# A change to a kernel

A Trainium2 kernel in Tile. Each change is traced through the code before it is run; then its result is given, and at the end why.

## The inputs

From the reference program:

~~~python
D_MODEL = 2048
BATCH = 1
SEQ = 1024
DEPTH = 1
F32 = jnp.float32
HEAD_DIM = 64
GROUP_WIDTH = D_MODEL // 4
D_MIX = 4 * GROUP_WIDTH
CONV_WIDTH = 3
RWKV_HEADS = GROUP_WIDTH // HEAD_DIM
RWKV_DECAY_RANK = 96
RWKV_A_RANK = 96
RWKV_GATE_RANK = 128
RWKV_GN_EPS = 64e-5
ATT_HEADS = GROUP_WIDTH // HEAD_DIM
ATT_KV_HEADS = max(1, ATT_HEADS // 4)
WINDOW = 128
ATT_BLOCK = 128
N_BUCKETS = 32
NEG_INF = -1e30
S5_CH = 16
S5_GROUPS = GROUP_WIDTH // S5_CH
S5_STATE = 64
N_EXPERT_GROUPS = 4
EXPERTS_PER_GROUP = 8
N_EXPERTS = N_EXPERT_GROUPS * EXPERTS_PER_GROUP
TOP_K = 2
D_EXPERT = D_MODEL // 4
MOE_BLOCK = 128
ALPHA = (2 * DEPTH) ** 0.25
BETA = (8 * DEPTH) ** -0.25
LN_EPS = 1e-5
RW_OFF = 3 * GROUP_WIDTH
RW_COLS = 3 * GROUP_WIDTH + RWKV_DECAY_RANK + RWKV_A_RANK + RWKV_GATE_RANK
ATT_OFF = RW_OFF + RW_COLS
ATT_Q = ATT_HEADS * HEAD_DIM
ATT_KV = ATT_KV_HEADS * HEAD_DIM
S5_OFF = ATT_OFF + ATT_Q + 2 * ATT_KV
N_IN = S5_OFF + GROUP_WIDTH
~~~

The reference program's inputs, by name, type and shape:

~~~text
x: float32 [1, 1024, 2048]
c: float32 [1, 2048]
w_ada: float32 [1, 2048, 12288]
b_ada: float32 [1, 12288]
ln_g: float32 [1, 2, 2048]
ln_b: float32 [1, 2, 2048]
w_in: float32 [1, 2048, 4672]
w_out: float32 [1, 2048, 2048]
conv_w: float32 [1, 3, 512]
rwkv_mu: float32 [1, 1856]
rwkv_w0: float32 [1, 512]
rwkv_w2: float32 [1, 96, 512]
rwkv_a0: float32 [1, 512]
rwkv_a2: float32 [1, 96, 512]
rwkv_g2: float32 [1, 128, 512]
rwkv_kk: float32 [1, 512]
rwkv_ka: float32 [1, 512]
rwkv_rk: float32 [1, 8, 64]
rwkv_gn_g: float32 [1, 512]
rwkv_gn_b: float32 [1, 512]
attn_sinks: float32 [1, 8]
rel_bias: float32 [32, 8]
s5_lambda_re: float32 [1, 32, 64]
s5_lambda_im: float32 [1, 32, 64]
s5_log_dt: float32 [1, 32]
s5_b_re: float32 [1, 32, 64, 16]
s5_b_im: float32 [1, 32, 64, 16]
s5_c_re: float32 [1, 32, 16, 64]
s5_c_im: float32 [1, 32, 16, 64]
s5_d: float32 [1, 32, 16]
s5_glu_w: float32 [1, 512, 512]
s5_glu_b: float32 [1, 512]
router_group_w: float32 [1, 2048, 4]
router_group_b: float32 [1, 4]
router_expert_w: float32 [1, 2048, 32]
router_expert_b: float32 [1, 32]
moe_w1: float32 [1, 32, 2048, 512]
moe_w3: float32 [1, 32, 2048, 512]
moe_w2: float32 [1, 32, 512, 2048]
~~~

## The kernel

This version passes the check below. Parts that the changes do not touch are left out, as marked.

~~~python
import math
import numpy as np
import concourse.bass as bass
import concourse.tile as tile
from concourse import mybir
from concourse.bass import ds
F32 = mybir.dt.float32
F32R = mybir.dt.float32r
I32 = mybir.dt.int32
AF = mybir.ActivationFunctionType
ALU = mybir.AluOpType
AX = mybir.AxisListType
PSUM = bass.MemoryType.PSUM
DRAM = bass.MemoryType.DRAM
D = 2048
S = 1024
HT = 512
KT = D // 128
ALPHA = 2.0 ** 0.25
LN_EPS = 1e-5
CDEC = math.exp(-0.5)
NCH = HT // 64
NEG = -1e30
NE, NOV = 32, 15
NB = NE + NOV
BIG = 1 << 16
TWO_PI = 2 * math.pi
MAGIC = 12582912.0
def _top(v, bits):
    i = np.float32(v).view(np.uint32) & np.uint32((0xFFFFFFFF << (24 - bits)) & 0xFFFFFFFF)
    return float(np.uint32(i).view(np.float32))
# ... lines 32 to 39 left out
    def rkv(i):
        return [("rkv"[j] + str(i), RW + 512 * j + 128 * i, 128) for j in range(3)]
    def conv(i):
        return [("bch"[j] + str(i), 512 * j + 128 * i, 128) for j in range(3)]
# ... lines 44 to 53 left out
GROUPS = _groups()
def _perm():
    idx = []
    for g in GROUPS:
        for _, c0, w in g:
            for c in (c0 if isinstance(c0, tuple) else (c0,)):
                idx.append((c, w // 2 if isinstance(c0, tuple) else w))
    return idx
VEC = {}
def _vec_rows():
    rows = []
    def add(name, src, parts):
        VEC[name] = len(rows)
        for a, n in parts:
            rows.append((src, a, n))
# ... lines 69 to 76 left out
VROWS = _vec_rows()
NV = len(VROWS)
# ... lines 79 to 111 left out
def _pack(d):
    at, cols, n = {}, [], 0
    for k, v in d.items():
        v = np.asarray(v, np.float32).reshape(128, -1)
        at[k] = (n, v.shape[1])
        cols.append(v)
        n += v.shape[1]
    return at, np.ascontiguousarray(np.concatenate(cols, 1))
_PER, _MIX, OH = _consts()
PER_AT, PER = _pack(_PER)
MIX_AT, MIX = _pack(_MIX)
class K:
    def __init__(s, tc, io):
        s.tc, s.nc, s.io = tc, tc.nc, io
        s.psb = {}
        s.psum = None
    def ps(s, tag, shape=(128, 512)):
        return s.psum.tile(list(shape), F32, name=tag, tag=tag, bufs=s.psb[tag])
    def t2(s, n=512, dt=F32):
        return s.M.tile([128, n], dt, name="t2", tag="t2", bufs=s.n2)
    def t4(s, n=1024):
        return s.M.tile([128, n], F32, name="t4", tag="t4", bufs=s.n4)
    def t8(s, n=2048):
        return s.M.tile([128, n], F32, name="t8", tag="t8", bufs=s.n8)
    def land(s):
        return s.LP.tile([128, 576], F32, name="land", tag="land", bufs=s.nland)
    def vc(s, name, i=0):
        j = VEC[name] + i
        return s.vecs[:, j:j + 1]
    def ln_stats(s, pool, x, tag):
        nc = s.nc
        st = pool.tile([128, 4, 6], F32, name="st" + tag, tag="st" + tag, bufs=2)
        for i in range(4):
            nc.vector.bn_stats(st[:, i], x[:, 512 * i:512 * i + 512])
        mv = pool.tile([128, 2], F32, name="mv" + tag, tag="mv" + tag, bufs=4)
        nc.vector.bn_aggr(mv, st)
        nc.vector.tensor_scalar(mv[:, 1:2], mv[:, 1:2], LN_EPS, None, op0=ALU.add)
        nc.scalar.activation(mv[:, 1:2], mv[:, 1:2], AF.Sqrt)
        nc.vector.reciprocal(mv[:, 1:2], mv[:, 1:2])
        return mv
    def norm(s, pool, out, x, tag):
        mv = s.ln_stats(pool, x, tag)
        s.nc.vector.tensor_scalar(out, x, mv[:, 0:1], mv[:, 1:2], op0=ALU.subtract, op1=ALU.mult)
    def run(s, out):
        tc, nc, io = s.tc, s.nc, s.io
        dr = s.dram = s.pool("dram", space=DRAM)
        s.hB_d = dr.tile([KT, 128, HT], F32, name="hB_d")
        s.yT_d = dr.tile([KT, 128, S], F32, name="yT_d")
        s.u_d = dr.tile([S, 512], F32, name="u_d")
        s.mod_d = dr.tile([4, D], F32, name="mod_d")
        s.F_d = dr.tile([8, 384], F32, name="F_d")
        s.F2_d = dr.tile([128, 8, 384], F32, name="F2_d")
        s.s5_tab = dr.tile([8, 128, 7, 4, 128], F32, name="s5_tab")
        s.r_d = dr.tile([S, D], F32, name="r_d")
        s.x1_d = dr.tile([S, D], F32, name="x1_d")
        s.h2_d = dr.tile([S, D], F32, name="h2_d")
        s.list_d = dr.tile([128 * NB, 4], F32, name="list_d")
        s.y_d = dr.tile([2 * S, D], F32, name="y_d")
        cp = s.cp = s.pool("const")
        s.per = cp.tile([128, PER.shape[1]], F32, name="per")
        nc.sync.dma_start(s.per, io["per"])
        s.vecs = cp.tile([128, NV], F32, name="vecs")
        nc.sync.dma_start(s.vecs, io["vecs"])
        s.c = {k: s.per[:, a:a + n] for k, (a, n) in PER_AT.items()}
        s.L = cp.tile([128, 8, 36], F32, name="logits")
        wp = s.W = tc.tile_pool(name="W", bufs=1)
# ... lines 178 to 182 left out
    def pool(s, name, **kw):
        return s.stack.enter_context(s.tc.tile_pool(name=name, bufs=1, **kw))
    def wload(s, src, width, k2):
        nc = s.nc
        with s.tc.high_priority(offset=s.prio):
            raw = s.W.tile([128, 2, 512], F32, name="wraw", tag="wraw", bufs=3)
            nc.sync.dma_start(raw[:, :, 0:width], src[256 * k2:256 * k2 + 256].rearrange("(k p) n -> p k n", p=128))
            hi = s.W.tile([128, 2, 512], F32R, name="whi", tag="whi", bufs=2)
            lo = s.W.tile([128, 2, 512], F32R, name="wlo", tag="wlo", bufs=2)
            nc.scalar.copy(hi[:, :, 0:width], raw[:, :, 0:width])
            nc.vector.tensor_sub(lo[:, :, 0:width], raw[:, :, 0:width], hi[:, :, 0:width].bitcast(F32))
        return hi, lo
    prio = 400
    def xsplit(s, src):
        nc = s.nc
        hh = s.W.tile([128, HT], F32R, name="hh", tag="hh", bufs=KT)
        hl = s.W.tile([128, HT], F32R, name="hl", tag="hl", bufs=KT)
        nc.scalar.copy(hh, src)
        nc.vector.tensor_sub(hl, src, hh.bitcast(F32))
        return hh, hl
    def mm3(s, out, a, b, start, stop):
        mm = s.nc.tensor.matmul
        mm(out, a[0], b[0], start=start, stop=False)
        mm(out, a[0], b[1], start=False, stop=False)
        mm(out, a[1], b[0], start=False, stop=stop)
# ... lines 208 to 212 left out
        src = s.io["w_in"][:, c0:c0 + width]
# ... lines 214 to 241 left out
    def token_tile(s, P, i):
        nc = s.nc
        x = P.tile([128, D], F32, name="x", tag="x", bufs=2)
        nc.sync.dma_start(x, s.io["x"][128 * i:128 * i + 128])
        s.norm(P, x, x, "x")
        return x
    def startup(s, P):
        nc, io, c = s.nc, s.io, s.c
        cs = s.cp.tile([128, KT], F32, name="cs")
        s.cs = cs
        nc.scalar.activation(cs, s.vecs[:, VEC["c"]:VEC["c"] + KT], AF.Silu)
        s.scp = s.cp.tile([128, KT], F32, name="scp")
        s.shc = s.cp.tile([128, KT], F32, name="shc")
        xs = [P.tile([128, HT], F32, name="xn", tag="xn", bufs=KT) for _ in range(KT)]
# ... lines 256 to 258 left out
                pt = s.ps("tp")
                for y in range(4):
                    nc.tensor.transpose(pt[:, 128 * y:128 * y + 128], x[:, 128 * (4 * q + y):128 * (4 * q + y) + 128], c["ident"])
# ... lines 262 to 268 left out
        for k2 in range(KT // 2):
            accm = []
            for j in range(2):
                a = P.tile([128, 256], F32, name="acm", tag="acm", bufs=2)
                for q in range(2):
                    w = P.tile([128, 8, 256], F32, name="wa", tag="wa", bufs=5)
# ... lines 275 to 282 left out
            pm = s.ps("tp")
# ... lines 284 to 290 left out
            for kk in range(2):
                k = 2 * k2 + kk
                raw = s.W.tile([128, 1024], F32, name="wraw", tag="wraw", bufs=3)
                nc.sync.dma_start(raw[:, 0:wd], io["w_in"][128 * k:128 * k + 128, 0:wd])
                hi = s.W.tile([128, 1024], F32R, name="whi", tag="whi", bufs=2)
                lo = s.W.tile([128, 1024], F32R, name="wlo", tag="wlo", bufs=2)
# ... lines 297 to 318 left out
                nc.tensor.transpose(pt[:, 128 * y:128 * y + 128], x[:, 128 * k:128 * k + 128], c["ident"])
# ... lines 320 to 323 left out
    def load_half(s, src, col0):
        r = []
        for k2 in range(KT // 2):
            raw = s.W.tile([128, 2, 512], F32, name="wraw", tag="wraw", bufs=3)
            s.nc.sync.dma_start(raw, src[2 * k2:2 * k2 + 2, :, col0:col0 + HT].rearrange("k p t -> p k t"))
            for kk in range(2):
                r.append(s.xsplit(raw[:, kk]))
        return r
    def mod_row(s, ci):
# ... lines 333 to 349 left out
        one = 0.0 if ci // 4 == 1 else 1.0
        nc.vector.scalar_tensor_tensor(b[0:1, 0:512], pm[0:1], one, b[0:1, 0:512], op0=ALU.add, op1=ALU.add)
        nc.sync.dma_start(s.mod_d[ci // 4:ci // 4 + 1, 512 * (ci % 4):512 * (ci % 4) + 512], b[0:1, 0:512])
    def emit(s, tile_, half, ap):
        s.nc.sync.dma_start(s.yT_d[tile_, :, HT * half:HT * half + HT], ap)
    def shift(s, t, idx, n, out, half):
        nc = s.nc
        nc.vector.tensor_copy(t[:n, 63:64], s.carry[:n, idx:idx + 1])
        if half == 0:
            nc.vector.tensor_copy(s.carry[:n, idx:idx + 1], t[:n, 575:576])
        d = s.t2()
        nc.vector.tensor_sub(d[:n, 0:HT], t[:n, 63:575], t[:n, 64:576])
        nc.vector.scalar_tensor_tensor(out, d[:n, 0:HT], s.vc("mu", idx)[:n], t[:n, 64:576], op0=ALU.mult, op1=ALU.add)
    def rw_lora(s, half, res):
        nc = s.nc
        s.lo = [s.LO.tile([128, HT], F32, name=f"lo{i}", tag=f"lo{i}", bufs=1) for i in range(3)]
        for i, (nm, n) in enumerate((("lw", 96), ("la", 96), ("lg", 128))):
            s.shift(res[nm], 12 + i, n, s.lo[i][:n], half)
        nc.scalar.activation(s.lo[0][:96], s.lo[0][:96], AF.Tanh)
        nc.scalar.activation(s.lo[2], s.lo[2], AF.Sigmoid)
    def rwkv(s, half, hp, res):
        nc, c, V, E = s.nc, s.c, s.nc.vector, s.nc.gpsimd
        T = lambda: s.t2()[:, 0:HT]
# ... lines 373 to 385 left out
        V.tensor_tensor_scan(cum, s.reset, sig, 0.0, op0=ALU.mult, op1=ALU.add)
# ... lines 387 to 393 left out
        DC = s.LO.tile([128, NCH], F32, name="DC", tag="DC", bufs=2)
# ... lines 395 to 407 left out
        AR = ARf.rearrange("p (a c t) -> p a c t", a=2, t=64)
        BK = BKf.rearrange("p (c a t) -> p c a t", a=2, t=64)
# ... lines 410 to 414 left out
        V.scalar_tensor_tensor(k0, a, 1.0, k0, op0=ALU.add, op1=ALU.mult)
# ... lines 416 to 421 left out
        NA = s.t4().rearrange("p (e x t) -> p e x t", e=2, t=64)
        RB = s.t8().rearrange("p (e x t) -> p e x t", e=2, t=128)
        WV = s.t4().rearrange("p (e x t) -> p e x t", e=2, t=64)
        G = s.t4().rearrange("p (q h t) -> p q h t", h=2, t=128)
# ... lines 426 to 438 left out
        nt_d = s.dram.tile([2 * NCH, 2, 32, 32], F32, name="nt_d", tag="nt_d", bufs=2)
# ... lines 440 to 442 left out
        NT = s.t4().rearrange("p (i t) -> p i t", t=32)
# ... lines 444 to 448 left out
                nc.tensor.transpose(pt[:, x * 128:(x + 1) * 128], BK[:, 4 * g + 2 * (x % 2) + x // 2].rearrange("p a t -> p (a t)"), c["ident"])
# ... lines 450 to 453 left out
                nc.tensor.transpose(pt[:, x * 128:(x + 1) * 128], vp[:, 64 * ch:64 * ch + 128], c["ident"])
            nc.scalar.copy(WV[64:128, :, 4 * g:4 * g + 4], pt[64:128].rearrange("p (e x t) -> p e x t", e=2, t=64))
        pt = s.ps("rwB")
        for q in range(NCH // 2):
            nc.tensor.transpose(pt[:, q * 128:(q + 1) * 128], AR[:, 0, 2 * q:2 * q + 2].rearrange("p c t -> p (c t)"), c["ident"])
# ... lines 459 to 466 left out
        X = s.t2(256).rearrange("p (j t) -> p j t", t=32)
        E.tensor_copy(X.rearrange("p j t -> p (j t)"), c["xinit"])
        E.memset(NT.rearrange("p i t -> p (i t)")[:, 0:1024:33], 1.0)
        for t in range(1, 32):
            tv = s.LO.tile([128, 8, 32], F32, name="tv", tag="tv", bufs=1)[:, :, 0:t + 1]
            V.tensor_tensor(tv, X[:, :, 0:t + 1], NT[:, 0:t + 1, t][:, None, :].to_broadcast([128, 8, t + 1]), op=ALU.mult)
            V.tensor_reduce(X[:, :, t], tv, axis=AX.X, op=ALU.add)
        XN = s.t2(256).rearrange("p (t j) -> p t j", t=32)
        E.tensor_copy(XN, X.rearrange("p j t -> p t j"))
        xt_d = s.dram.tile([2 * NCH, 2, 4, 8, 32], F32, name="xt_d", tag="xt_d", bufs=2)
        xn_d = s.dram.tile([4, 2 * NCH, 2, 32, 8], F32, name="xn_d", tag="xn_d", bufs=2)
# ... lines 478 to 480 left out
        XT = s.t2().rearrange("p (x t) -> p x t", t=64)
# ... lines 482 to 495 left out
        Q = s.t2(256).rearrange("p (x j) -> p x j", j=32)
# ... lines 497 to 506 left out
        XA = s.t4().rearrange("p (e x t) -> p e x t", e=2, t=64)
# ... lines 508 to 516 left out
        PT = s.t2().rearrange("p (c t) -> p c t", t=64)
        R = AR[:, 1]
# ... lines 519 to 528 left out
        py = s.ps("rwA")
# ... lines 530 to 561 left out
        nc, V = s.nc, s.nc.vector
# ... lines 563 to 586 left out
    def at_kv(s, half, res):
        nc = s.nc
        if half:
            nc.vector.tensor_copy(s.kT[:, 0:128], s.kT[:, HT:HT + 128])
            nc.vector.tensor_copy(s.vt[:, 0], s.vt[:, 4])
        nc.vector.tensor_copy(s.kT[:, 128:], res["ak"][:, 64:576])
        pv = s.ps("rwB")
        for b in range(4):
            nc.tensor.transpose(pv[:, b * 128:b * 128 + 128], res["av"][:, 64 + b * 128:64 + b * 128 + 128], s.c["ident"])
        nc.scalar.copy(s.vt[:, 1:5], pv.rearrange("p (b d) -> p b d", b=4))
    def attention(s, half, res):
        nc, c, V = s.nc, s.c, s.nc.vector
        q = [res["q" + str(i)] for i in range(4)]
        bias = s.t8().rearrange("p (h j) -> p h j", h=8)
        nc.sync.dma_start(bias, bass.AP(tensor=s.F2_d.tensor, offset=s.F2_d.offset + 127, ap=[[8 * 384 - 1, 128], [384, 8], [1, 256]]))
        yo = [s.t2()[:, 0:HT] for _ in range(4)]
        for b in range(4):
# ... lines 604 to 618 left out
            sm = s.LO.tile([128, 8, 5], F32, name="sm", tag="sm", bufs=2)
# ... lines 620 to 633 left out
            for kv in range(2):
                for kb in kbs:
                    pt = s.ps("rwB")
                    for h in range(4):
                        nc.tensor.transpose(pt[:, h * 128:h * 128 + 128], Sc[:, 4 * kv + h, kb * 128:kb * 128 + 128], c["ident"])
                    PT = s.t2()[:, 0:512]
# ... lines 640 to 646 left out
        for i in range(4):
            s.emit(8 + i, half, yo[i])
    def s5_exp(s, x, n, P):
        V = s.nc.vector
        s.s5n += 1
        k, r, y = [P.tile([128, n], F32, name=f"e{s.s5n}_{i}") for i in range(3)]
        ki = P.tile([128, n], I32, name=f"e{s.s5n}i")
# ... lines 654 to 662 left out
        V.tensor_scalar(y, y, 1.0, None, op0=ALU.add)
        V.tensor_scalar(ki, k, 127.0, 8388608.0, op0=ALU.add, op1=ALU.mult)
        V.tensor_mul(y, y, ki.bitcast(F32))
        return y
    def s5_params(s, P, keep):
        nc, c, io, V = s.nc, s.c, s.io, s.nc.vector
        s.s5n = 0
        def t(*sh):
            s.s5n += 1
            return P.tile([128, *sh], F32, name=f"p{s.s5n}")
        def kp(*sh):
            s.s5n += 1
            return keep.tile([128, *sh], F32, name=f"kp{s.s5n}")
# ... lines 676 to 740 left out
        V.tensor_scalar(zi, zi, sg, None, op0=ALU.mult)
    def s5_tables(s, gb):
        nc, c, io, V = s.nc, s.c, s.io, s.nc.vector
        E = nc.gpsimd
        gs = slice(4 * gb, 4 * gb + 4)
        T = [s.t2()[:, 0:512].rearrange("p (g q) -> p g q", g=4) for _ in range(7)]
        F = s.t4()[:, 0:960].rearrange("p (g m c) -> p g m c", g=4, c=16)
        W = s.t2()[:, 0:512].rearrange("p (g m c) -> p g m c", g=4, c=16)
        X = s.t2()[:, 0:512].rearrange("p (g m c) -> p g m c", g=4, c=16)
        par = s.t4()[:, 0:512].rearrange("p (a g c) -> p a g c", a=8, c=16)
        b1, b2, c1, c2, bS, bW, cm, w1 = [par[:, i] for i in range(8)]
        for i, nm in enumerate(("s5_b1", "s5_b2", "s5_c1", "s5_c2")):
            nc.sync.dma_start(par[:, i], io[nm][:, gs])
        bc = lambda x: x[:, gs][:, :, None].to_broadcast([128, 4, 16])
        V.tensor_mul(bS, b1, bc(s.zr))
        V.tensor_mul(w1, b2, bc(s.zi))
        V.tensor_add(bS, bS, w1)
        V.tensor_mul(bW, b2, bc(s.zr))
        V.tensor_mul(w1, b1, bc(s.zi))
        V.tensor_sub(bW, bW, w1)
        V.tensor_scalar(cm, c1, c["sgn"], -1.0, op0=ALU.mult, op1=ALU.mult)
        E.memset(F[:, :, 8:], 0.0)
        def prod(out, p1, q1, p2, q2, op):
            for g in range(4):
                pb = lambda p: p[:, :, 4 * gb + g][:, :, None].to_broadcast([128, 8, 16])
                qb = lambda q: q[:, g][:, None, :].to_broadcast([128, 8, 16])
                E.tensor_tensor(out[:, g], pb(p1), qb(q1), op=ALU.mult)
                E.tensor_tensor(X[:, g], pb(p2), qb(q2), op=ALU.mult)
            E.tensor_tensor(out, out, X, op=op)
        prod(F[:, :, 0:8], s.prv, bS, s.piv, bW, ALU.add)
        prod(W, s.prv, bW, s.piv, bS, ALU.subtract)
        for src, k in ((F, 0), (W, 1)):
            pt = s.ps("rwB")
            for x in range(4):
                nc.tensor.transpose(pt[:, x * 128:x * 128 + 128], src[:, x, 0:8].rearrange("p m c -> p (m c)"), c["ident"])
            nc.scalar.copy(T[k], pt.rearrange("p (x q) -> p x q", x=4))
        pt = s.ps("rwB")
        for x in range(4):
            for tau in range(8):
                nc.tensor.matmul(pt[:, x * 128 + tau * 16:x * 128 + tau * 16 + 16], F[:, x, 7 - tau:15 - tau].rearrange("p m c -> p (m c)"),
                                 cm[:, x], start=True, stop=True)
        nc.scalar.copy(T[4], pt.rearrange("p (x q) -> p x q", x=4))
        H = T[2].rearrange("p g (m c) -> p g m c", c=16)
        Hs = T[3].rearrange("p g (m c) -> p g m c", c=16)
# ... lines 785 to 804 left out
    def s5_run(s):
        nc, c, io, V, E = s.nc, s.c, s.io, s.nc.vector, s.nc.gpsimd
        yT = []
        uv = s.u_d.rearrange("(j t) c -> j t c", t=8)
        v4 = lambda p: p.rearrange("p (x q) -> p x q", x=4)
        H2 = lambda: v4(s.t2()[:, 0:512])
        for ct in range(4):
            Y = s.t4().rearrange("p (t c) -> p t c", c=128)
            for gh in range(2):
                gq = 2 * ct + gh
                T = [H2() for _ in range(7)]
                for k in range(7):
                    nc.sync.dma_start(T[k], s.s5_tab[gq, :, k])
                U = s.t2()[:, 0:512].rearrange("p (t c) -> p t c", c=64)
                nc.sync.dma_start(U, uv[:, :, 64 * gq:64 * gq + 64])
                db = s.LO.tile([128, 64], F32, name="db", tag="db", bufs=2)
# ... lines 821 to 827 left out
                for x in range(4):
                    nc.tensor.transpose(pu[:, x * 128:x * 128 + 128], Uc[:, x], c["ident"])
                Ut = H2()
                nc.scalar.copy(Ut, v4(pu))
                p1, p2 = s.ps("rwB"), s.ps("rwB")
                for x in range(4):
# ... lines 834 to 839 left out
                Z = H2()
# ... lines 841 to 846 left out
                V.tensor_mul(Y2[:, :, 1:], Z, T[6])
                py = s.ps("rwA")
                for x in range(4):
                    o = py[:, x * 128:x * 128 + 128]
                    nc.tensor.matmul(o, Ut[:, x], T[4][:, x], start=True, stop=False)
                    nc.tensor.matmul(o, Y1[:, x, 0:128], T[2][:, x], start=False, stop=False)
                    nc.tensor.matmul(o, Y2[:, x, 0:128], T[3][:, x], start=False, stop=True)
                pyv = py.rearrange("p (x t c) -> p x t c", x=4, c=16)
                Yv = Y[:, :, 64 * gh:64 * gh + 64].rearrange("p t (g c) -> p g t c", c=16)
                for x in range(4):
                    V.tensor_add(Yv[:, x], Yv[:, x], pyv[:, x])
            nc.scalar.activation(Y, Y, AF.Gelu_apprx_tanh)
            yt = s.t4().rearrange("p (j t) -> p j t", t=8)
            yT.append(yt)
            for tq in range(2):
                pt = s.ps("rwB")
                for x in range(4):
                    nc.tensor.transpose(pt[:, x * 128:x * 128 + 128], Y[:, 4 * tq + x], c["ident"])
                nc.scalar.copy(yt[:, :, 4 * tq:4 * tq + 4].rearrange("p j x -> p x j"), pt.rearrange("p (x j) -> p x j", x=4))
        yf = [y.rearrange("p j t -> p (j t)") for y in yT]
        for n in range(4):
            gl = s.t2()[:, 0:512].rearrange("p (k n) -> p k n", k=4)
            nc.sync.dma_start(gl, io["s5_glu_w"][:, 128 * n:128 * n + 128].rearrange("(k p) n -> p k n", p=128))
            for half in range(2):
                hs = slice(HT * half, HT * half + HT)
                pg = s.ps("rwA")
                for k in range(4):
# ... lines 874 to 878 left out
    def startup_and_mix(s):
        tc, nc, io = s.tc, s.nc, s.io
        s.gcol = [0]
        for g in GROUPS:
            s.gcol.append(s.gcol[-1] + sum(w for _, _, w in g))
        s.h = {}
        s.nland = 6
        with tc.tile_pool(name="LP", bufs=1, side=s.R) as s.LP:
            with tc.tile_pool(name="start", bufs=1, side=s.R) as P, tc.tile_pool(name="ps0", bufs=1, space=PSUM) as s.psum:
                s.psb = {"acc": 6, "tp": 2}
                res = s.startup(P)
            s.n2, s.n4, s.n8 = 12, 6, 2
            with tc.tile_pool(name="LO", bufs=1, side=s.R) as s.LO:
                mix = s.LO.tile([128, MIX.shape[1]], F32, name="mix")
# ... lines 893 to 895 left out
                with tc.tile_pool(name="s5p", bufs=1, side=s.R) as P5:
                    s.s5_params(P5, s.LO)
                with tc.tile_pool(name="M", bufs=1, side=s.R) as s.M, tc.tile_pool(name="ps1", bufs=1, space=PSUM) as s.psum:
                    s.psb = {"acc": 4, "rwA": 1, "rwB": 2, "rwS": 1}
                    s.mixers(res)
    def mixers(s, res):
        nc, io = s.nc, s.io
        s.reset = s.LO.tile([128, HT], mybir.dt.bfloat16, name="reset")
        nc.gpsimd.memset(s.reset, 1.0)
        nc.gpsimd.memset(s.reset[:, 0:HT:64], 0.0)
        s.lw = []
        for nm, n in (("rwkv_w2", 96), ("rwkv_a2", 96), ("rwkv_g2", 128)):
            t = s.LO.tile([128, 512], F32, name=nm)
            nc.sync.dma_start(t[:n], io[nm])
            s.lw.append(t)
        s.carry = s.LO.tile([128, 15], F32, name="carry")
        nc.gpsimd.memset(s.carry, 0.0)
        s.zc = s.LO.tile([128, 8], F32, name="zc")
        nc.gpsimd.memset(s.zc, 0.0)
        s.St = [s.LO.tile([128, 64], F32, name=f"St{i}") for i in range(4)]
        for t in s.St:
            nc.gpsimd.memset(t, 0.0)
        s.kT = s.LO.tile([128, 128 + HT], F32, name="kT")
        s.vt = s.LO.tile([128, 5, 128], F32, name="vt")
        s.sinks = s.LO.tile([128, 8], F32, name="sinks")
# ... lines 921 to 923 left out
        for i in range(4, 8):
            todo.append(lambda i=i: s.norm_b(i))
        for gb in range(8):
            todo.append(lambda gb=gb: s.s5_tables(gb))
            todo.append(lambda gb=gb: s.mod_row(2 * gb))
            todo.append(lambda gb=gb: s.mod_row(2 * gb + 1))
        nleft = sum(1 for _ in GROUPS) - 2 + len(GROUPS)
        for half in range(2):
# ... lines 932 to 934 left out
            for gi in range(len(GROUPS)):
                if not (half == 0 and gi < 2):
                    res.update(s.group(gi, half))
                nm = GROUPS[gi][0][0]
# ... lines 939 to 948 left out
                elif nm == "s5" and half == 1:
                    s.s5_run()
                res = {k: v for k, v in res.items() if k not in [x[0] for x in GROUPS[gi]]}
                if gi >= 1:
                    n = 3 if half == 0 else len(todo)
                    for _ in range(min(n, len(todo))):
                        todo.pop(0)()
    def out_and_route(s):
        tc, nc, io, c, V = s.tc, s.nc, s.io, s.c, s.nc.vector
        with tc.tile_pool(name="O", bufs=1, side=s.R) as O, tc.tile_pool(name="ps2", bufs=1, space=PSUM) as s.psum:
            s.psb = {"acc": 5, "tp": 2, "lg": 1}
            def row(src, nm):
                t = O.tile([128, D], F32, name=nm)
                nc.sync.dma_start(t, src.to_broadcast([128, D]))
                return t
            g1 = row(s.mod_d[0:1], "g1")
            sh2 = row(s.mod_d[1:2], "sh2")
            sc2 = row(s.mod_d[2:3], "sc2")
            lg = row(io["ln_g"][0:1], "lg1")
            lb = row(io["ln_b"][0:1], "lb1")
            wr = O.tile([128, KT, 36], F32, name="wr")
            nc.sync.dma_start(wr[:, :, 0:4], io["router_group_w"].rearrange("(k p) n -> p k n", p=128))
            nc.sync.dma_start(wr[:, :, 4:36], io["router_expert_w"].rearrange("(k p) n -> p k n", p=128))
            br = O.tile([128, 36], F32, name="br")
            nc.sync.dma_start(br[:, 0:4], io["router_group_b"].to_broadcast([128, 4]))
            nc.sync.dma_start(br[:, 4:36], io["router_expert_b"].to_broadcast([128, 32]))
            pre = O.tile([128, NB, 4], F32, name="pre")
            nc.gpsimd.memset(pre.bitcast(I32), BIG)
            nc.sync.dma_start(s.list_d.rearrange("(p b) c -> p b c", b=NB), pre)
            for half in range(2):
                y = s.load_half(s.yT_d, HT * half)
                for n in range(4):
                    acc = [s.ps("acc") for _ in range(4)]
                    ns = slice(512 * n, 512 * n + 512)
                    xs = []
                    for j in range(4):
                        x = O.tile([128, 512], F32, name="xp", tag="xp", bufs=4)
                        r0 = HT * half + 128 * j
                        nc.sync.dma_start(x, io["x"][r0:r0 + 128, ns])
                        xs.append(x)
                    for k2 in range(KT // 2):
                        hi, lo = s.wload(io["w_out"][:, ns], 512, k2)
                        for kk in range(2):
                            k = 2 * k2 + kk
                            hh, hl = y[k]
                            for j in range(4):
                                sl = slice(128 * j, 128 * j + 128)
                                s.mm3(acc[j], (hh[:, sl], hl[:, sl]), (hi[:, kk], lo[:, kk]), k == 0, k == KT - 1)
                    for j in range(4):
                        t = O.tile([128, 512], F32, name="rp", tag="rp", bufs=3)
                        V.tensor_mul(t, acc[j], g1[:, ns])
                        V.scalar_tensor_tensor(t, xs[j], ALPHA, t, op0=ALU.mult, op1=ALU.add)
                        r0 = HT * half + 128 * j
                        nc.sync.dma_start(s.r_d[r0:r0 + 128, ns], t)
                for j in range(4):
                    i = 4 * half + j
                    rows = slice(128 * i, 128 * i + 128)
                    r = O.tile([128, D], F32, name="r", tag="r", bufs=2)
                    nc.sync.dma_start(r, s.r_d[rows])
# ... lines 1008 to 1011 left out
                    h = O.tile([128, D], F32, name="h2", tag="h2", bufs=2)
# ... lines 1013 to 1017 left out
                    for q in range(4):
                        pt = s.ps("tp")
                        for x in range(4):
                            nc.tensor.transpose(pt[:, x * 128:x * 128 + 128], h[:, 128 * (4 * q + x):128 * (4 * q + x) + 128], c["ident"])
                        hT = O.tile([128, 512], F32, name="hT", tag="hT", bufs=2)
                        nc.scalar.copy(hT, pt)
                        for x in range(4):
                            k = 4 * q + x
# ... lines 1026 to 1028 left out
    def route(s, P):
        nc, c, V, L = s.nc, s.c, s.nc.vector, s.L
        n = [0]
        def t(*shape, dt=F32):
            n[0] += 1
            return P.tile([128, *shape], dt, name=f"ro{n[0]}")
        def first(eq, m, w):
            sc = t(8, m)
            V.tensor_tensor(sc, eq, c["desc"][:, None, 0:m].to_broadcast([128, 8, m]), op=ALU.mult)
            mx = t(8)
            V.tensor_reduce(mx, sc, axis=AX.X, op=ALU.max)
            V.tensor_tensor(w, sc, mx[:, :, None].to_broadcast([128, 8, m]), op=ALU.is_equal)
        def top(v, m, w):
            mx = t(8)
            V.tensor_reduce(mx, v, axis=AX.X, op=ALU.max)
            eq = t(8, m)
            V.tensor_tensor(eq, v, mx[:, :, None].to_broadcast([128, 8, m]), op=ALU.is_equal)
            first(eq, m, w)
            return mx
# ... lines 1048 to 1053 left out
        gv = t(8)
        V.tensor_reduce(gv, ge, axis=AX.X, op=ALU.add)
        V.reciprocal(gv, gv)
        ev, tmp = t(8, 8), t(8, 8)
        for g in range(4):
            o = og[:, :, g:g + 1].to_broadcast([128, 8, 8])
            V.tensor_mul(ev if g == 0 else tmp, L[:, :, 4 + 8 * g:12 + 8 * g], o)
            if g:
                V.tensor_add(ev, ev, tmp)
        oe = [t(8, 8), t(8, 8)]
        m1 = top(ev, 8, oe[0])
        e2 = t(8, 8)
        V.scalar_tensor_tensor(e2, oe[0], -3.0e38, ev, op0=ALU.mult, op1=ALU.add)
        m2 = top(e2, 8, oe[1])
        w = t(8, 2)
# ... lines 1069 to 1072 left out
        V.tensor_scalar(q, d, 1.0, None, op0=ALU.add)
# ... lines 1074 to 1080 left out
        M = t(8, 32)
# ... lines 1082 to 1084 left out
        for i in range(8):
            V.tensor_add(Mc[:, i + 1], Mc[:, i], M[:, i])
        f = lambda a: a.rearrange("p a b -> p (a b)")
        pp = s.ps("tp")
        nc.tensor.matmul(pp[:, 0:256], c["tri"], f(M), start=True, stop=False)
        nc.tensor.matmul(pp[:, 0:256], c["ones"], f(Mc[:, 0:8]), start=False, stop=True)
        pc = s.ps("tp")
        nc.tensor.matmul(pc[:, 0:32], c["ones"], Mc[:, 8], start=True, stop=True)
        pos = t(8, 32)
# ... lines 1094 to 1098 left out
        nb = t(32)
        V.tensor_reduce(nb, gt, axis=AX.X, op=ALU.add)
        one = t(32)
        V.memset(one, 1.0)
        ci = t(32)
        V.tensor_tensor_scan(ci, one, nb, 0.0, op0=ALU.mult, op1=ALU.add)
        cx = t(32)
        V.tensor_sub(cx, ci, nb)
        le = t(NOV, 32)
        V.tensor_tensor(le, ci[:, None, :].to_broadcast([128, NOV, 32]), c["iota"][:, 0:NOV, None].to_broadcast([128, NOV, 32]), op=ALU.is_le)
        es = t(NOV + 1)
        V.tensor_reduce(es[:, 0:NOV], le, axis=AX.X, op=ALU.add)
        V.tensor_copy(es[:, NOV:], ci[:, 31:32])
        V.tensor_scalar(es[:, 0:NOV], es[:, 0:NOV], 31.0, None, op0=ALU.min)
        s.es = s.cp.tile([128, NOV + 1], I32, name="es")
        V.tensor_copy(s.es, es)
        stores = []
        for j in range(2):
            a = t(8, 32)
            pj, ei, cv = t(8), t(8), t(8)
            for src, dst in ((pos, pj), (c["iota"][:, None, 0:32].to_broadcast([128, 8, 32]), ei), (cx[:, None, :].to_broadcast([128, 8, 32]), cv)):
                V.tensor_mul(a, Oh[j], src)
                V.tensor_reduce(dst, a, axis=AX.X, op=ALU.add)
            ov = t(8)
            V.tensor_scalar(ov, pj, 128.0, None, op0=ALU.is_ge)
            bq = t(8, 7)
            V.tensor_tensor(bq, pj[:, :, None].to_broadcast([128, 8, 7]), c["thr1"][:, None, :].to_broadcast([128, 8, 7]), op=ALU.is_gt)
            pb = t(8)
            V.tensor_reduce(pb, bq, axis=AX.X, op=ALU.add)
            rw = t(8)
            V.scalar_tensor_tensor(rw, pb, -128.0, pj, op0=ALU.mult, op1=ALU.add)
            t1 = t(8)
            V.tensor_add(t1, cv, pb)
# ... lines 1132 to 1134 left out
            V.tensor_add(t1, t1, ei)
            sl = t(8)
            V.scalar_tensor_tensor(sl, rw, float(NB), t1, op0=ALU.mult, op1=ALU.add)
            si = t(8, dt=I32)
            V.tensor_copy(si, sl)
            pay = t(8, 4)
            pi = pay.bitcast(I32)
            V.memset(pay, 0.0)
            V.tensor_copy(pi[:, :, 0], c["tok"])
            V.tensor_scalar(pi[:, :, 1], c["tok"], 2.0, float(j), op0=ALU.mult, op1=ALU.add)
            V.tensor_copy(pay[:, :, 2], w[:, :, j])
            for i in range(8):
                st = nc.gpsimd.indirect_dma_start(out=s.list_d, out_offset=bass.IndirectOffsetOnAxis(ap=si[:, i:i + 1], axis=0),
                                                  in_=pay[:, i], in_offset=None)
                for o in stores:
                    s.tc.declare_no_dep(st.ins, o.ins, reason="each slot is one assignment's")
                stores.append(st)
        s.lst = s.cp.tile([128, NB, 4], F32, name="lst")
        nc.sync.dma_start(s.lst.rearrange("p b c -> p (b c)"), s.list_d.rearrange("(p b) c -> p (b c)", b=NB))
    def gather(s, xg, idx):
        s.nc.gpsimd.indirect_dma_start(out=xg, out_offset=None, in_=s.h2_d, in_offset=bass.IndirectOffsetOnAxis(ap=idx, axis=0),
                                       bounds_check=S - 1, oob_is_err=False)
    def esplit(s, raw):
        nc = s.nc
        hi = s.EP.tile([128, 2048], F32R, name="ehi", tag="ehi", bufs=2)
        lo = s.EP.tile([128, 2048], F32R, name="elo", tag="elo", bufs=2)
        nc.scalar.copy(hi, raw)
        nc.vector.tensor_sub(lo, raw, hi.bitcast(F32))
        return hi, lo
    def eload(s, w1, w3, w2):
        nc = s.nc
        rw = []
        def load(src):
            r = s.ER.tile([128, 2048], F32, name="eraw", tag="eraw", bufs=9)
            nc.sync.dma_start(r if src.shape[0] == 128 else r.rearrange("p (k n) -> p k n", k=4),
                              src if src.shape[0] == 128 else src.rearrange("(k p) n -> p k n", p=128))
            rw.append(r)
        for q in range(4):
            for w in (w1, w3):
                load(w[512 * q:512 * q + 512])
        for q in range(4):
            load(w2[128 * q:128 * q + 128])
        return rw
    def ex_x(s, xg):
        nc, c, P = s.nc, s.c, s.EP
        xh = P.tile([128, 16, 128], F32R, name="xh", tag="xh", bufs=2)
        xl = P.tile([128, 16, 128], F32R, name="xl", tag="xl", bufs=2)
        for q in range(4):
            pt = s.ps("tp")
            for x in range(4):
                nc.tensor.transpose(pt[:, x * 128:x * 128 + 128], xg[:, (4 * q + x) * 128:(4 * q + x) * 128 + 128], c["ident"])
            f = lambda a: a[:, 4 * q:4 * q + 4].rearrange("p k n -> p (k n)")
            nc.scalar.copy(f(xh), pt)
            nc.vector.tensor_sub(f(xl), pt, f(xh).bitcast(F32))
        return xh, xl
    def ex_h(s, x, rw, ph, qs):
        for q in qs:
            for j in range(2):
                hi, lo = s.esplit(rw[2 * q + j])
                for y in range(4):
                    k = 4 * q + y
                    sl = slice(512 * y, 512 * y + 512)
                    s.mm3(ph[j], (x[0][:, k], x[1][:, k]), (hi[:, sl], lo[:, sl]), k == 0, k == 15)
    def ex_act(s, ph):
        nc, c, P = s.nc, s.c, s.EP
        a = P.tile([128, 512], F32, name="act", tag="act", bufs=2)
        nc.scalar.activation(a, ph[0], AF.Silu)
        nc.vector.tensor_mul(a, a, ph[1])
        pt = s.ps("tp")
        for x in range(4):
            nc.tensor.transpose(pt[:, x * 128:x * 128 + 128], a[:, x * 128:x * 128 + 128], c["ident"])
        ah = P.tile([128, 4, 128], F32R, name="ah", tag="ah", bufs=2)
        al = P.tile([128, 4, 128], F32R, name="al", tag="al", bufs=2)
        f = lambda a: a.rearrange("p k n -> p (k n)")
        nc.scalar.copy(f(ah), pt)
        nc.vector.tensor_sub(f(al), pt, f(ah).bitcast(F32))
        return ah, al
    def ex_y(s, a, rw, lst):
        nc, P = s.nc, s.EP
        py = [s.ps("y") for i in range(4)]
        for k in range(4):
            hi, lo = s.esplit(rw[8 + k])
            for i in range(4):
                sl = slice(512 * i, 512 * i + 512)
                s.mm3(py[i], (a[0][:, k], a[1][:, k]), (hi[:, sl], lo[:, sl]), k == 0, k == 3)
        yo = P.tile([128, 2048], F32, name="yo", tag="yo", bufs=2)
        for i in range(4):
            sl = slice(512 * i, 512 * i + 512)
            nc.vector.scalar_tensor_tensor(yo[:, sl], py[i], lst[:, 2:3], s.g2[:, sl], op0=ALU.mult, op1=ALU.mult)
        return nc.gpsimd.indirect_dma_start(out=s.y_d, out_offset=bass.IndirectOffsetOnAxis(ap=lst[:, 1:2].bitcast(I32), axis=0), in_=yo,
                                            in_offset=None, bounds_check=2 * S - 1, oob_is_err=False)
    def experts_and_end(s, out):
        tc, nc, io, V = s.tc, s.nc, s.io, s.nc.vector
        w1, w3, w2 = io["moe_w1"], io["moe_w3"], io["moe_w2"]
        with tc.tile_pool(name="ER", bufs=1) as s.ER, tc.tile_pool(name="EP", bufs=1, side=s.R) as s.EP, \
                tc.tile_pool(name="ps3", bufs=1, space=PSUM) as s.psum:
            s.psb = {"h": 3, "y": 4, "tp": 1}
            P = s.EP
            s.g2 = P.tile([128, D], F32, name="g2")
            nc.sync.dma_start(s.g2, s.mod_d[3:4].to_broadcast([128, D]))
            xgs = [P.tile([128, D], F32, name=f"xg{i}") for i in range(2)]
            for x in xgs:
                nc.gpsimd.memset(x, 0.0)
            prev, stores = None, []
            for e in range(NE + 1):
                if e < NE:
                    rw = s.eload(w1[e], w3[e], w2[e])
                    s.gather(xgs[e % 2], s.lst[:, e, 0:1].bitcast(I32))
                    x = s.ex_x(xgs[e % 2])
                    ph = [s.ps("h"), s.ps("h")]
                    s.ex_h(x, rw, ph, (0,))
                if prev:
                    stores.append(s.ex_y(*prev))
                    for o in stores[:-1]:
                        tc.declare_no_dep(stores[-1].ins, o.ins, reason="each row is one assignment's")
                if e < NE:
                    s.ex_h(x, rw, ph, (1, 2, 3))
                    prev = (s.ex_act(ph), rw, s.lst[:, e])
            f1, f3, f2 = [w.rearrange("e k n -> (e k) n") for w in (w1, w3, w2)]
            nov = nc.values_load(s.es[0:1, NOV:NOV + 1], min_val=0, max_val=NOV)
            with tc.For_i(0, nov) as i:
                ev = nc.sync.value_load(s.es[0:1, ds(i, 1)], min_val=0, max_val=NE - 1)
                lt = P.tile([128, 4], F32, name="lt")
                V.tensor_copy(lt, s.lst.rearrange("p b c -> p (b c)")[:, ds(4 * i + 4 * NE, 4)])
                rw = s.eload(f1[ds(ev * D, D)], f3[ds(ev * D, D)], f2[ds(ev * 512, 512)])
                s.gather(xgs[0], lt[:, 0:1].bitcast(I32))
                x = s.ex_x(xgs[0])
                ph = [s.ps("h"), s.ps("h")]
                s.ex_h(x, rw, ph, range(4))
                s.ex_y(s.ex_act(ph), rw, lt)
        with tc.tile_pool(name="F", bufs=1) as P:
            lg = P.tile([128, D], F32, name="lg2")
            lb = P.tile([128, D], F32, name="lb2")
            nc.sync.dma_start(lg, io["ln_g"][1:2].to_broadcast([128, D]))
            nc.sync.dma_start(lb, io["ln_b"][1:2].to_broadcast([128, D]))
            for i in range(8):
                rows = slice(128 * i, 128 * i + 128)
                x1 = P.tile([128, D], F32, name="x1", tag="x1", bufs=3)
                nc.sync.dma_start(x1, s.x1_d[rows])
                y = P.tile([128, 2, D], F32, name="y", tag="y", bufs=3)
                nc.sync.dma_start(y, s.y_d[256 * i:256 * i + 256].rearrange("(p j) d -> p j d", j=2))
                nc.gpsimd.tensor_tensor(y[:, 0], y[:, 0], y[:, 1], op=ALU.add)
                V.scalar_tensor_tensor(x1, x1, ALPHA, y[:, 0], op0=ALU.mult, op1=ALU.add)
                mv = s.ln_stats(P, x1, "f")
                V.scalar_tensor_tensor(x1, x1, mv[:, 0:1], lg, op0=ALU.subtract, op1=ALU.mult)
                V.scalar_tensor_tensor(x1, x1, mv[:, 1:2], lb, op0=ALU.mult, op1=ALU.add)
                nc.sync.dma_start(out[rows], x1)
def build(tc, io, out):
    from contextlib import ExitStack
    with ExitStack() as st:
        k = K(tc, io)
        k.stack = st
        k.R = "right"
        k.run(out)
def arrays(inp):
    C = np.ascontiguousarray
# ... lines 1291 to 1303 left out
    a["w_out"] = np.concatenate([w[:1024]] + [w[1024 + 64 * h:1088 + 64 * h] for i in range(4) for h in (i, i + 4)] + [w[1536:]], 0)
    st = lambda p, q: C(np.concatenate([p, q], 0))
    lr, li = inp["s5_lambda_re"][0].T, inp["s5_lambda_im"][0].T
    a["s5_lr"], a["s5_li"] = st(lr, lr), st(li, li)
    br, bi = [inp[k][0].transpose(1, 0, 2) for k in ("s5_b_re", "s5_b_im")]
    cr, ci = [inp[k][0].transpose(2, 0, 1) for k in ("s5_c_re", "s5_c_im")]
    a["s5_b1"], a["s5_b2"], a["s5_c1"], a["s5_c2"] = st(br, bi), st(bi, br), st(cr, ci), st(ci, cr)
    v = np.zeros((NV, 128), np.float32)
    for i, (src, c0, n) in enumerate(VROWS):
        v[i, :n] = inp[src].reshape(-1)[c0:c0 + n]
    a["vecs"] = C(v.T)
    a["per"], a["mix"], a["oh"] = PER, MIX, OH
    return {k: C(v) for k, v in a.items()}
def kernel(**inputs):
    import concourse.bacc as bacc
    from concourse.bass_utils import run_bass_kernel_spmd
    inp = {k: np.asarray(v) for k, v in inputs.items()}
    arr = arrays(inp)
    nc = bacc.Bacc("TRN2", target_bir_lowering=False, num_devices=1)
    io = {k: nc.dram_tensor("in_" + k, v.shape, F32, kind="ExternalInput").ap() for k, v in arr.items()}
    out = nc.dram_tensor("out", (S, D), F32, kind="ExternalOutput").ap()
    with tile.TileContext(nc) as tc:
        build(tc, io, out)
    r = run_bass_kernel_spmd(nc, [{"in_" + k: v for k, v in arr.items()}], core_ids=[0])
    return r.results[0]["out"].reshape(1, S, D)
~~~

## The check

Each version is built for the chip and then run in the instruction-level simulator with its race detector on. The run must end, and the outputs must be finite and agree with the reference within bounds. A version can fail by a data race, a semaphore race, a deadlock, NaN or inf, wrong values, a read of memory that it has not written, or a refusal by the build. The simulator fills memory that was never written with NaN and refuses most reads of bytes that still belong to an earlier tile. Tile gives a tile its slot at its first write; tiles of one tag take their slots in the order in which the code first writes them, while other ready work may be reordered; a deadlock over slots is found when the kernel is built. The race detector takes semaphore waits and drains, with what follows from them, as order. Queue order serves between TensorE's matmuls and transposes, except in the row-tile case below; on another engine it does not order a compute instruction's write after an earlier compute instruction's read, whatever the distance. It also counts as data races, when nothing orders them, two engines on one PSUM bank and 32-partition quadrant, reads included; two matmuls from different row tiles of one tiling mode into one bank and quadrant; and two Pool instructions in which different Q7 cores both read or both write the same 16 partitions, the cores being counted from each operand's start partition. A wait on an engine's compute instruction covers its earlier compute instructions. Most reads of SBUF or PSUM bytes last written under another tensor's name are refused, padding included.

## Change 1, to the kernel above

~~~diff
--- before.py
+++ after.py
@@ -1154,114 +1154,123 @@
     def gather(s, xg, idx):
         s.nc.gpsimd.indirect_dma_start(out=xg, out_offset=None, in_=s.h2_d, in_offset=bass.IndirectOffsetOnAxis(ap=idx, axis=0),
                                        bounds_check=S - 1, oob_is_err=False)
-    def esplit(s, raw):
+    def eraw(s, src):
         nc = s.nc
-        hi = s.EP.tile([128, 2048], F32R, name="ehi", tag="ehi", bufs=2)
-        lo = s.EP.tile([128, 2048], F32R, name="elo", tag="elo", bufs=2)
-        nc.scalar.copy(hi, raw)
-        nc.vector.tensor_sub(lo, raw, hi.bitcast(F32))
+        r = s.ER.tile([128, 2048], F32, name="eraw", tag="eraw", bufs=s.nraw)
+        nc.sync.dma_start(r.rearrange("p (k n) -> p k n", k=4), src.rearrange("(k p) n -> p k n", p=128))
+        hi = s.EP.tile([128, 2048], F32R, name="ehi", tag="ehi", bufs=s.nsp)
+        lo = s.EP.tile([128, 2048], F32R, name="elo", tag="elo", bufs=s.nsp)
+        nc.scalar.copy(hi, r)
+        nc.vector.tensor_sub(lo, r, hi.bitcast(F32))
         return hi, lo
-    def eload(s, w1, w3, w2):
-        nc = s.nc
-        rw = []
-        def load(src):
-            r = s.ER.tile([128, 2048], F32, name="eraw", tag="eraw", bufs=9)
-            nc.sync.dma_start(r if src.shape[0] == 128 else r.rearrange("p (k n) -> p k n", k=4),
-                              src if src.shape[0] == 128 else src.rearrange("(k p) n -> p k n", p=128))
-            rw.append(r)
-        for q in range(4):
-            for w in (w1, w3):
-                load(w[512 * q:512 * q + 512])
-        for q in range(4):
-            load(w2[128 * q:128 * q + 128])
-        return rw
-    def ex_x(s, xg):
+    def ex_x(s, xg, x, qs):
         nc, c, P = s.nc, s.c, s.EP
-        xh = P.tile([128, 16, 128], F32R, name="xh", tag="xh", bufs=2)
-        xl = P.tile([128, 16, 128], F32R, name="xl", tag="xl", bufs=2)
-        for q in range(4):
+        if not x:
+            x += [P.tile([128, 16, 128], F32R, name="xh", tag="xh", bufs=2), P.tile([128, 16, 128], F32R, name="xl", tag="xl", bufs=2)]
+        xh, xl = x
+        for q in qs:
             pt = s.ps("tp")
-            for x in range(4):
-                nc.tensor.transpose(pt[:, x * 128:x * 128 + 128], xg[:, (4 * q + x) * 128:(4 * q + x) * 128 + 128], c["ident"])
+            for y in range(4):
+                nc.tensor.transpose(pt[:, y * 128:y * 128 + 128], xg[:, (4 * q + y) * 128:(4 * q + y) * 128 + 128], c["ident"])
             f = lambda a: a[:, 4 * q:4 * q + 4].rearrange("p k n -> p (k n)")
             nc.scalar.copy(f(xh), pt)
             nc.vector.tensor_sub(f(xl), pt, f(xh).bitcast(F32))
-        return xh, xl
-    def ex_h(s, x, rw, ph, qs):
-        for q in qs:
-            for j in range(2):
-                hi, lo = s.esplit(rw[2 * q + j])
-                for y in range(4):
-                    k = 4 * q + y
-                    sl = slice(512 * y, 512 * y + 512)
-                    s.mm3(ph[j], (x[0][:, k], x[1][:, k]), (hi[:, sl], lo[:, sl]), k == 0, k == 15)
-    def ex_act(s, ph):
-        nc, c, P = s.nc, s.c, s.EP
+    def ex_h(s, b, q, j):
+        hi, lo = s.eraw(b["w"][j][512 * q:512 * q + 512])
+        for y in range(4):
+            k = 4 * q + y
+            sl = slice(512 * y, 512 * y + 512)
+            s.mm3(b["ph"][j], (b["x"][0][:, k], b["x"][1][:, k]), (hi[:, sl], lo[:, sl]), k == 0, k == 15)
+    def ex_act(s, b):
+        nc, P = s.nc, s.EP
         a = P.tile([128, 512], F32, name="act", tag="act", bufs=2)
-        nc.scalar.activation(a, ph[0], AF.Silu)
-        nc.vector.tensor_mul(a, a, ph[1])
+        nc.scalar.activation(a, b["ph"][0], AF.Silu)
+        nc.vector.tensor_mul(a, a, b["ph"][1])
+        b["a"] = a
+    def ex_at(s, b):
+        nc, c, P, a = s.nc, s.c, s.EP, b["a"]
         pt = s.ps("tp")
         for x in range(4):
             nc.tensor.transpose(pt[:, x * 128:x * 128 + 128], a[:, x * 128:x * 128 + 128], c["ident"])
-        ah = P.tile([128, 4, 128], F32R, name="ah", tag="ah", bufs=2)
-        al = P.tile([128, 4, 128], F32R, name="al", tag="al", bufs=2)
-        f = lambda a: a.rearrange("p k n -> p (k n)")
-        nc.scalar.copy(f(ah), pt)
-        nc.vector.tensor_sub(f(al), pt, f(ah).bitcast(F32))
-        return ah, al
-    def ex_y(s, a, rw, lst):
+        ah = P.tile([128, 512], F32R, name="ah", tag="ah", bufs=2)
+        al = P.tile([128, 512], F32R, name="al", tag="al", bufs=2)
+        nc.scalar.copy(ah, pt)
+        nc.vector.tensor_sub(al, pt, ah.bitcast(F32))
+        b["at"] = ah, al
+    def ex_y(s, b):
         nc, P = s.nc, s.EP
-        py = [s.ps("y") for i in range(4)]
-        for k in range(4):
-            hi, lo = s.esplit(rw[8 + k])
-            for i in range(4):
-                sl = slice(512 * i, 512 * i + 512)
-                s.mm3(py[i], (a[0][:, k], a[1][:, k]), (hi[:, sl], lo[:, sl]), k == 0, k == 3)
+        ah, al = b["at"]
+        lst = b["lst"]
         yo = P.tile([128, 2048], F32, name="yo", tag="yo", bufs=2)
         for i in range(4):
+            hi, lo = s.eraw(b["w"][2][:, 512 * i:512 * i + 512])
+            py = s.ps("y")
+            for k in range(4):
+                sl, a = slice(512 * k, 512 * k + 512), slice(128 * k, 128 * k + 128)
+                s.mm3(py, (ah[:, a], al[:, a]), (hi[:, sl], lo[:, sl]), k == 0, k == 3)
             sl = slice(512 * i, 512 * i + 512)
-            nc.vector.scalar_tensor_tensor(yo[:, sl], py[i], lst[:, 2:3], s.g2[:, sl], op0=ALU.mult, op1=ALU.mult)
-        return nc.gpsimd.indirect_dma_start(out=s.y_d, out_offset=bass.IndirectOffsetOnAxis(ap=lst[:, 1:2].bitcast(I32), axis=0), in_=yo,
-                                            in_offset=None, bounds_check=2 * S - 1, oob_is_err=False)
+            nc.vector.scalar_tensor_tensor(yo[:, sl], py, lst[:, 2:3], s.g2[:, sl], op0=ALU.mult, op1=ALU.mult)
+        st = nc.gpsimd.indirect_dma_start(out=s.y_d, out_offset=bass.IndirectOffsetOnAxis(ap=lst[:, 1:2].bitcast(I32), axis=0), in_=yo,
+                                          in_offset=None, bounds_check=2 * S - 1, oob_is_err=False)
+        for o in s.stores:
+            s.tc.declare_no_dep(st.ins, o.ins, reason="each row is one assignment's")
+        s.stores.append(st)
+    def ex_block(s, n, w, x, prev):
+        b = {"w": w, "x": x, "lst": s.lst[:, n], "ph": [s.ps("h"), s.ps("h")]}
+        xg = s.xgs[(n + 1) % 2]
+        if n + 1 < NB:
+            s.gather(xg, s.lst[:, n + 1, 0:1].bitcast(I32))
+        s.ex_h(b, 0, 0)
+        s.ex_h(b, 0, 1)
+        if prev:
+            s.ex_at(prev)
+        s.ex_h(b, 1, 0)
+        if prev:
+            s.ex_y(prev)
+        s.ex_h(b, 1, 1)
+        b["xn"] = []
+        for q in (2, 3):
+            for j in range(2):
+                s.ex_h(b, q, j)
+                if n + 1 < NB:
+                    s.ex_x(xg, b["xn"], (2 * (q - 2) + j,))
+        s.ex_act(b)
+        return b
     def experts_and_end(s, out):
         tc, nc, io, V = s.tc, s.nc, s.io, s.nc.vector
         w1, w3, w2 = io["moe_w1"], io["moe_w3"], io["moe_w2"]
+        s.nraw, s.nsp = 8, 3
         with tc.tile_pool(name="ER", bufs=1) as s.ER, tc.tile_pool(name="EP", bufs=1, side=s.R) as s.EP, \
                 tc.tile_pool(name="ps3", bufs=1, space=PSUM) as s.psum:
-            s.psb = {"h": 3, "y": 4, "tp": 1}
+            s.psb = {"h": 4, "y": 2, "tp": 2}
             P = s.EP
             s.g2 = P.tile([128, D], F32, name="g2")
             nc.sync.dma_start(s.g2, s.mod_d[3:4].to_broadcast([128, D]))
-            xgs = [P.tile([128, D], F32, name=f"xg{i}") for i in range(2)]
-            for x in xgs:
+            s.xgs = [P.tile([128, D], F32, name=f"xg{i}") for i in range(2)]
+            for x in s.xgs:
                 nc.gpsimd.memset(x, 0.0)
-            prev, stores = None, []
-            for e in range(NE + 1):
-                if e < NE:
-                    rw = s.eload(w1[e], w3[e], w2[e])
-                    s.gather(xgs[e % 2], s.lst[:, e, 0:1].bitcast(I32))
-                    x = s.ex_x(xgs[e % 2])
-                    ph = [s.ps("h"), s.ps("h")]
-                    s.ex_h(x, rw, ph, (0,))
-                if prev:
-                    stores.append(s.ex_y(*prev))
-                    for o in stores[:-1]:
-                        tc.declare_no_dep(stores[-1].ins, o.ins, reason="each row is one assignment's")
-                if e < NE:
-                    s.ex_h(x, rw, ph, (1, 2, 3))
-                    prev = (s.ex_act(ph), rw, s.lst[:, e])
+            s.stores = []
+            s.gather(s.xgs[0], s.lst[:, 0, 0:1].bitcast(I32))
+            x, b = [], None
+            s.ex_x(s.xgs[0], x, range(4))
+            for e in range(NE):
+                b = s.ex_block(e, (w1[e], w3[e], w2[e]), x, b)
+                x = b["xn"]
             f1, f3, f2 = [w.rearrange("e k n -> (e k) n") for w in (w1, w3, w2)]
             nov = nc.values_load(s.es[0:1, NOV:NOV + 1], min_val=0, max_val=NOV)
-            with tc.For_i(0, nov) as i:
-                ev = nc.sync.value_load(s.es[0:1, ds(i, 1)], min_val=0, max_val=NE - 1)
-                lt = P.tile([128, 4], F32, name="lt")
-                V.tensor_copy(lt, s.lst.rearrange("p b c -> p (b c)")[:, ds(4 * i + 4 * NE, 4)])
-                rw = s.eload(f1[ds(ev * D, D)], f3[ds(ev * D, D)], f2[ds(ev * 512, 512)])
-                s.gather(xgs[0], lt[:, 0:1].bitcast(I32))
-                x = s.ex_x(xgs[0])
-                ph = [s.ps("h"), s.ps("h")]
-                s.ex_h(x, rw, ph, range(4))
-                s.ex_y(s.ex_act(ph), rw, lt)
+            def more(i, b):
+                if i == NOV:
+                    s.ex_at(b)
+                    s.ex_y(b)
+                    return
+                with tc.If(nov > i) as cmp:
+                    ev = nc.sync.value_load(s.es[0:1, i:i + 1], min_val=0, max_val=NE - 1)
+                    w = f1[ds(ev * D, D)], f3[ds(ev * D, D)], f2[ds(ev * 512, 512)]
+                    more(i + 1, s.ex_block(NE + i, w, b["xn"], b))
+                with cmp.Else():
+                    s.ex_at(b)
+                    s.ex_y(b)
+            s.ex_at(b); s.ex_y(b)
         with tc.tile_pool(name="F", bufs=1) as P:
             lg = P.tile([128, D], F32, name="lg2")
             lb = P.tile([128, D], F32, name="lb2")
~~~

### Trace

1. The diff, hunk by hunk.
- `esplit` and `eload` are replaced by `eraw`: one weight DMA into tag `eraw` (`s.nraw` = 8, was 9), then the split into `ehi`/`elo` (`s.nsp` = 3, was 2).
- `ex_x` takes a list `x` and a range `qs`. It fills `xh`/`xl` (2 slots each) in parts, through `tp`.
- `ex_h` does one (q, j) pair. `ex_act` stores `b["a"]`, and `ex_at` makes `ah`/`al` as [128, 512].
- `ex_y` goes by output column block i, with one `y` bank each, then stores to `y_d`. The `declare_no_dep` calls move inside it.
- `ex_block` is new. It gathers block n+1 into `xgs[(n + 1) % 2]` and interleaves the previous block's tail.
- `psb` becomes h 4, y 2, tp 2.
- `for e in range(NE + 1)` becomes a loop over 32 blocks. The `tc.For_i(0, nov)` loop is removed, `def more(i, b)` is added, and `s.ex_at(b); s.ex_y(b)` follows it.

2. Weight shapes. For `w1[e]`, `b["w"][j][512 * q:512 * q + 512]` is [512, 512], viewed as p, 4, 512. For q=0, y=0..3, k=0..3 the slice `512 * y` holds rows 128k..128k+127. For q=3, k reaches 15 and stop is set. For `w2[e]`, `[:, 512 * i:512 * i + 512]` is [512, 512], so slice `512 * k` holds rows 128k of column block i. `ah[:, 128k:128k+128]` is the transpose of columns 128k of `a`. The contraction and the output columns both agree.

3. PSUM. 4 + 2 + 2 = 8 banks, each tile 128 x 512 fp32 = 2 KiB. Block 0 holds two `h` banks and block 1 the other two. Block 2 needs block 0's, whose last readers are `nc.scalar.activation(a, b["ph"][0], AF.Silu)` and the `tensor_mul`, both before block 1's end. Groups for j=0 and j=1 are interleaved but lie in different banks, so one start flag does not clear the other's bits. For `y`, i=2 waits for the `scalar_tensor_tensor` of i=0, which needs nothing later. No cycle forms.

4. SBUF slots. Can three `ehi`/`elo` slots block? Each pair is consumed by the twelve matmuls that follow its split; those need `x` (made in the previous block) or `ah`/`al` (made by `ex_at` before `ex_y`). `xh`: block 0 reads slot A, block 0's q=2,3 part writes slot B, and block 1 writes A after block 0's matmuls. Every release depends on earlier work only.

5. SBUF space, in KiB per partition. Before: eraw 72, ehi/elo 32, xh/xl 32, act 4, ah/al 8, yo 16, g2 8, xg 16 = 188. After: 64 + 48 + 32 + 4 + 8 + 16 + 8 + 16 = 196. Against about 208 usable, 12 remain for the constants. `lst` is 752 bytes and `logits` 1152. The widths of `per` and `vecs` come from left-out lines (`_consts`, `_vec_rows`), so the total is not closed in bytes, but named uses such as `ident`, `tri` and `ones` take 512 bytes each and leave room.

6. Gather hazards. Block n gathers into `xgs[(n + 1) % 2]`; that buffer was last read by `ex_x` in block n-2. Both accesses are traced on the same tile, so Tile orders them. Block 0 gathers `xgs[1]`, memset to 0 first, and rows out of bounds keep finite data. In block 31, `n + 1 < NB` is 32 < 47, so list block 32 is gathered and transposed into an `xn` that nobody reads. `s.lst[:, 32]` is written, since `lst` covers NB = 47 blocks.

7. Stores. `declare_no_dep` takes away the direct dependences among the 32 scatters to `y_d`. Does the final read wait for all of them? The same form stands in `route`, where 16 undependent scatters into `list_d` precede one read, in a kernel that passes the check. Distinct assignments have distinct rows 2*tok + j, so the scatters do not overlap. GpSimd touches only SBUF and DRAM here; DVE operations take at most one PSUM input; `ah`/`al` are written whole before use.

8. Python flow. `if not x` appends once, and later calls find two entries. `b` is None in block 0 and a dict afterwards. After the loop `b` is block 31, so its tail is emitted once by `s.ex_at(b); s.ex_y(b)`.

9. Who now runs blocks 32 to 46? Previously `with tc.For_i(0, nov) as i` did, reading `lst` columns `4 * i + 4 * NE`. Now the `tc.If(nov > i)` chain lives only in the body of `more`. The sole call to `more` is inside `more` itself. Nothing at the outer level calls it; the line after its definition is the tail of block 31. `nov` is loaded and then unused. No overflow block is ever computed.

10. What does that leave out? `route` puts an assignment with position below 128 in block e and the others in blocks 32 and up (`ov`, `pb`, `cv`). Each such assignment owns one row of `y_d`. `y_d` is a DRAM tile written only by the scatters of `ex_y`; no line fills it beforehand. The last loop reads all 2048 rows: `nc.sync.dma_start(y, s.y_d[256 * i:256 * i + 256]...)`. A row of an overflow assignment was never written and holds NaN.

11. Does any expert exceed 128? There are 2048 assignments over 32 experts, 64 on average. A balanced router would stay below 128. The router input is modulated by `sc2` and `sh2`, rows shared by all tokens, and there are router biases; both shift every token towards the same group and experts. One favoured group with 40 % of the tokens and an expert chosen by a third of them already gives 137. The data are not printed. The shape of the change (a prefetch of block 32 inside block 31, fifteen nested levels) suggests that overflow blocks carry real work, but does not prove it.

12. Weighing. Slots, banks, shapes and order close. The one fault is the uncalled `more`: certain in code, visible only if `nov` is above 0. If it is, the last loop reads unwritten `y_d` rows, which hold NaN, and this also is a read of never-written memory; NaN is the likelier way it shows. If every expert has at most 128 assignments, the version passes, with the early gather into `xgs` as its riskiest access, closed by the traced dependence on the same tile. The forecast is NaN.

Verdict before the run: it produces NaN or inf (chance of passing: 30 in 100).

### Result

The version produced NaN or inf.

~~~text
NonfiniteError: y_d_68 has 94208 nan elements, 17.96875%
~~~

## Trying a fix

Steps 9 and 10 found it: `more` is never called. The 94208 NaN elements at 17.96875% make 524288 elements read, one 256-row load of `y_d`, with 46 rows unwritten. Blocks from `NE` on must run; a self-contained loop carries no tile across nested branches.

~~~diff
--- before.py
+++ after.py
@@ -1259,17 +1259,22 @@
             f1, f3, f2 = [w.rearrange("e k n -> (e k) n") for w in (w1, w3, w2)]
             nov = nc.values_load(s.es[0:1, NOV:NOV + 1], min_val=0, max_val=NOV)
-            def more(i, b):
-                if i == NOV:
-                    s.ex_at(b)
-                    s.ex_y(b)
-                    return
-                with tc.If(nov > i) as cmp:
-                    ev = nc.sync.value_load(s.es[0:1, i:i + 1], min_val=0, max_val=NE - 1)
-                    w = f1[ds(ev * D, D)], f3[ds(ev * D, D)], f2[ds(ev * 512, 512)]
-                    more(i + 1, s.ex_block(NE + i, w, b["xn"], b))
-                with cmp.Else():
-                    s.ex_at(b)
-                    s.ex_y(b)
-            s.ex_at(b); s.ex_y(b)
+            s.ex_at(b)
+            s.ex_y(b)
+            s.stores = []
+            with tc.For_i(0, nov) as i:
+                ev = nc.sync.value_load(s.es[0:1, ds(i, 1)], min_val=0, max_val=NE - 1)
+                lt = P.tile([128, 4], F32, name="lt")
+                V.tensor_copy(lt, s.lst.rearrange("p b c -> p (b c)")[:, ds(4 * i + 4 * NE, 4)])
+                w = f1[ds(ev * D, D)], f3[ds(ev * D, D)], f2[ds(ev * 512, 512)]
+                s.gather(s.xgs[0], lt[:, 0:1].bitcast(I32))
+                x = []
+                s.ex_x(s.xgs[0], x, range(4))
+                b = {"w": w, "x": x, "lst": lt, "ph": [s.ps("h"), s.ps("h")]}
+                for q in range(4):
+                    for j in range(2):
+                        s.ex_h(b, q, j)
+                s.ex_act(b)
+                s.ex_at(b)
+                s.ex_y(b)
         with tc.tile_pool(name="F", bufs=1) as P:
             lg = P.tile([128, D], F32, name="lg2")
~~~

Each of the `nov` overflow blocks now gathers, computes and scatters its rows, so every row of `y_d` is written. One iteration holds two of four `h` banks and one of two `xh` slots, and `lt` adds 16 bytes before padding. Clearing `s.stores` keeps dependence exemptions outside the loop. The remaining risk is the column slice of `w2` at a register-held offset, which the earlier loop did not use; it is modest. Chance of passing: 86 in 100.

The patched version passed the check.

The run confirms that computing the overflow blocks cures the fault: the patched version passed, and it was not run on a chip. The patch gives up the `tc.If` chain and, for those blocks, the early gather and the interleaved tail; the 32 expert blocks keep theirs. Under `n + 1 < NB`, block 31 still gathers and transposes list block 32 into an `xn` nobody reads.

## Why change 1 failed

A DRAM tile holds only what the kernel stores in it, and every row that a later load covers has to be stored first. The rule comes from the check, in which memory never written holds NaN. Before the change, the body of `tc.For_i(0, nov)` ended in `s.ex_y(s.ex_act(ph), rw, lt)`, which scattered the overflow rows.

By the code a chip is harmed too: those rows would hold whatever DRAM held, in place of an expert's contribution. Not run.

The trace in hindsight. The forecast was right, by the true cause. Step 9 decided it ("Nothing at the outer level calls it") and step 10 followed the missing scatters to the final read.

Step 11 was a guess about the routing data. The result settles it: at least 46 assignments overflowed in the reported slice, so `nov` was above 0. Step 5 rested on the left-out widths of `per` and `vecs`; the build did go through, so space and slots held for this program, and they held again with the loop of the patched version. The low chance of a pass allowed for a balanced router, which these inputs do not have.

To carry over. When the body of a loop is moved into a Python helper that emits instructions, look for the call from outside the helper; a recursive call inside it does not count. Then list which DRAM rows only the dropped body wrote and which later load reads them all.
